# A change to a kernel

A Trainium2 kernel in Tile. Each change is traced through the code before it is run; then its result is given, and at the end why.

## The inputs

From the reference program:

~~~python
D_MODEL = 1024
BATCH = 1
SEQ = 256
DEPTH = 2
HEAD_DIM = 64
ROPE_THETA = 10000.0
Q_BLOCK = 128
LN_EPS = 1e-5
A_HEADS = 4
A_KV_RANK = 128
A_IDX_HEADS = 4
A_IDX_DIM = 64
A_TOPK_MAX = 256
B_HEADS = 4
B_BLOCK = 256
B_TOPK_BLOCKS = 3
C_HEADS = 8
C_KV_HEADS = 2
C_WINDOW = 128
N_BRANCH = 3
A_W = A_HEADS * HEAD_DIM
B_W = B_HEADS * HEAD_DIM
C_W = C_HEADS * HEAD_DIM
MIX_W = A_W + B_W + C_W
IN_SIZES = (A_W, A_KV_RANK, A_IDX_HEADS * A_IDX_DIM, A_IDX_DIM, A_IDX_HEADS,
            B_W, B_W, B_W,
            C_W, C_KV_HEADS * HEAD_DIM, C_KV_HEADS * HEAD_DIM,
            N_BRANCH * D_MODEL)
N_IN = sum(IN_SIZES)
N_EXPERTS = 16
N_GROUPS = 4
EXPERTS_PER_GROUP = N_EXPERTS // N_GROUPS
TOP_K = 2
D_EXPERT = 512
DN_ALPHA = (2 * DEPTH) ** 0.25
DN_BETA = (8 * DEPTH) ** -0.25
kernel_name = "hybrid_dsa_moba_swa_groupmoe_deepnorm"
_drawn_inputs = setup_inputs
def setup_inputs(seed: int = 0) -> dict:
    key = jax.random.key(seed)
    ks = jax.random.split(key, 20)
    nrm = lambda k, shape, scale: jax.random.normal(k, shape, jnp.float32) * scale
    w_branch = jnp.concatenate([
        nrm(ks[5], (DEPTH, A_W, D_MODEL), A_W ** -0.5),
        nrm(ks[6], (DEPTH, B_W, D_MODEL), B_W ** -0.5),
        nrm(ks[7], (DEPTH, C_W, D_MODEL), C_W ** -0.5)], axis=1)
    return {
        "x": nrm(ks[0], (BATCH, SEQ, D_MODEL), 1.0),
        "w_in": nrm(ks[1], (DEPTH, D_MODEL, N_IN), D_MODEL ** -0.5),
        "a_w_uk": nrm(ks[2], (DEPTH, A_KV_RANK, HEAD_DIM), A_KV_RANK ** -0.5),
        "a_w_uv": nrm(ks[3], (DEPTH, A_KV_RANK, HEAD_DIM), A_KV_RANK ** -0.5),
        "c_sinks": nrm(ks[4], (DEPTH, C_HEADS), 1.0),
        "w_branch": w_branch,
        "w_o": nrm(ks[8], (DEPTH, D_MODEL, D_MODEL), D_MODEL ** -0.5 * DN_BETA),
        "ln1_g": 1.0 + nrm(ks[9], (DEPTH, D_MODEL), 0.01),
        "ln1_b": nrm(ks[10], (DEPTH, D_MODEL), 0.01),
        "router_w": nrm(ks[11], (D_MODEL, N_EXPERTS), D_MODEL ** -0.5),
        "router_b": nrm(ks[12], (N_EXPERTS,), 0.01),
        "moe_w_gate": nrm(ks[13], (DEPTH, N_EXPERTS, D_MODEL, D_EXPERT), D_MODEL ** -0.5),
        "moe_w_up": nrm(ks[14], (DEPTH, N_EXPERTS, D_MODEL, D_EXPERT), D_MODEL ** -0.5),
        "moe_w_down": nrm(ks[15], (DEPTH, N_EXPERTS, D_EXPERT, D_MODEL), D_EXPERT ** -0.5 * DN_BETA),
        "ln2_g": 1.0 + nrm(ks[16], (DEPTH, D_MODEL), 0.01),
        "ln2_b": nrm(ks[17], (DEPTH, D_MODEL), 0.01),
    }
def setup_inputs(seed=0):
    import zlib
    import numpy as np
    out = dict(_drawn_inputs(seed))
    spreads = {}
    factors = {'c_sinks': 8.0, 'ln2_g': 2.929, 'ln2_b': 3.213}
    for name, (base, spread) in spreads.items():
        noise = np.random.default_rng([zlib.crc32(name.encode()), seed]).standard_normal(out[name].shape)
        drawn = base * np.exp(spread * noise) if base else spread * noise
        out[name] = __import__('jax').numpy.asarray(drawn.astype(out[name].dtype))
    for name, factor in factors.items():
        out[name] = (out[name] * factor).astype(out[name].dtype)
    return out
~~~

## The kernel

This version passes the check below. Parts that the changes do not touch are left out, as marked.

~~~python
# ... lines 1 to 5 stand in the diff
from concourse import mybir
from concourse._compat import with_exitstack
F32 = mybir.dt.float32
F32R = mybir.dt.float32r
I32 = mybir.dt.int32
AF = mybir.ActivationFunctionType
OP = mybir.AluOpType
AX = mybir.AxisListType
D = 1024
S = 256
T = 2
KD = D // 128
DEPTH = 2
HD = 64
NE = 16
DE = 512
CAP = 64
ALPHA = (2 * DEPTH) ** 0.25
EPS = 1e-5
NEG = -1.0e30
# ... lines 26 to 32 stand in the diff
          ("tri01", 128), ("upper", 128), ("cos", 128), ("sin", 128), ("iota", 64), ("rev4", 4),
          ("iota16", 16), ("nhalf", 1)]
CO = {}
_c = 0
# ... lines 37 to 40 left out
def make_consts():
# ... lines 42 to 60 left out
    put("iota", np.broadcast_to(np.arange(1, 65), (128, 64)))
    put("rev4", np.broadcast_to(4 - np.arange(4), (128, 4)))
    put("iota16", np.broadcast_to(np.arange(16), (128, 16)))
    put("nhalf", np.full((128, 1), -0.5))
    return c
# ... lines 66 to 72 stand in the diff
    big = ctx.enter_context(tc.tile_pool(name="big", bufs=nslots))
    wk = ctx.enter_context(tc.tile_pool(name="wk", bufs=nwork))
    sm = ctx.enter_context(tc.tile_pool(name="sm", bufs=2))
    pp = ctx.enter_context(tc.tile_pool(name="pp", bufs=1, space=bass.MemoryType.PSUM))
    ctx.enter_context(tc.manual_schedule())
    held = {"w": 0, "o": 0}
    target = {"o": 14}
    def slot(shape, dt, name, kind="o"):
        held[kind] += 1
        assert held["w"] + held["o"] <= nslots, (name, held)
        return big.tile(shape, dt, tag="s", name=name)
    def drop(n=1, kind="o"):
        held[kind] -= n
    def work(shape=(128, 512), dt=F32, name="wt"):
        return wk.tile(list(shape), dt, tag="w", name=name)
    def small(cols, name, dt=F32, p=128):
        return sm.tile([p, cols], dt, tag=name, name=name)
    def pmm(name="pm"):
        return pp.tile([128, 512], F32, tag="mm", name=name, bufs=4)
    def psc(name="ps"):
        return pp.tile([128, 512], F32, tag="sc", name=name, bufs=2)
    def ptp(name="pt"):
        return pp.tile([128, 512], F32, tag="tp", name=name, bufs=2)
# ... lines 96 to 121 left out
    def load_one():
        key, src, shape = loads[nxt[0]]
        nxt[0] += 1
        t = slot(shape, F32, "w_" + "_".join(map(str, key)), kind="w")
        nc.sync.dma_start(t, src)
        loaded[key] = t
    def pump():
        while nxt[0] < len(loads) and held["w"] < nslots - target["o"]:
            load_one()
    def get(key):
        while key not in loaded:
            load_one()
        return loaded.pop(key)
# ... lines 135 to 162 stand in the diff
    ident = cc("ident")
# ... lines 164 to 170 stand in the diff
            V.tensor_tensor(lo, src, hi.bitcast(F32), op=OP.subtract)
# ... lines 172 to 181 stand in the diff
        V.tensor_scalar(rs, mv[:, 1:2], EPS, None, op0=OP.add)
# ... lines 183 to 201 stand in the diff
        xh = slot([128, KD, S], F32R, "xh")
        xl = slot([128, KD, S], F32R, "xl")
        qk1 = slot([128, 8, S], F32, "qk1")
        qk2 = slot([128, 8, S], F32, "qk2")
        misc = slot([128, 2048], F32, "misc")
        oo = []
        th = []
        IQ, IK, QA, KA, CK = 0, 2, 3, 5, 6
# ... lines 210 to 212 left out
        am = misc[:, 1280:1664]
        iw = small(8, "iw").rearrange("p (t h) -> p t h", t=T)
        for j in range(4):
            p = ptp()
# ... lines 217 to 223 stand in the diff
        stages = [(c, q) for c in range(15) for q in range(4)]
        raw = {}
        staged = {}
        def stage(i):
# ... lines 228 to 238 left out
        def rope(dst, p, nh, t, dup=None):
            a, b = work(), work()
            n = nh * HD
            V.tensor_tensor(a[:, :n].rearrange("p (h d) -> p h d", h=nh), p.rearrange("p (h d) -> p h d", h=nh),
                            cosv[:, t, None, :].to_broadcast([128, nh, HD]), op=OP.mult)
            pv = p.rearrange("p (h s d) -> p h s d", h=nh, s=2)
            V.tensor_tensor(b[:, :n].rearrange("p (h s d) -> p h s d", h=nh, s=2), pv[:, :, ::-1, :],
                            sinv[:, t, None, :].rearrange("p o (s d) -> p o s d", s=2).to_broadcast([128, nh, 2, 32]),
                            op=OP.mult)
# ... lines 248 to 276 stand in the diff
            msk = cc("tri") if qb == 0 else cst[:, CO["zero"]:CO["zero"] + 256]
            for half in range(2):
                p = psc()
                r = slice(64 * half, 64 * half + 64)
                for j in range(2):
                    PE.matmul(p[:, nk * j:nk * j + nk], qk1[r, IQ + j, 128 * qb:128 * qb + 128],
                              qk1[r, IK, 0:nk], start=True, stop=True)
                r = work()
                A.activation(r[:, :2 * nk], p[:, :2 * nk], AF.Relu)
                for j in range(2):
# ... lines 287 to 293 stand in the diff
            amk = am[:, 0:128] if qb == 0 else am[:, 128:384]
            c01 = cc("tri01") if qb == 0 else cst[:, CO["one"]:CO["one"] + 256]
            for r in range(TOPK // 8):
# ... lines 297 to 321 stand in the diff
                PE.matmul(p[:, 128 * t:128 * t + 128], act[:, 128 * t:128 * t + 128],
                          uv[:, l].rearrange("p a d -> p (a d)"), start=True, stop=True)
# ... lines 324 to 365 stand in the diff
                for j, (q, k, msk, vc, snk, op_) in enumerate(heads):
                    PE.matmul(p[:, nk * j:nk * j + nk], q[rows_, 128 * qb:128 * qb + 128], k[rows_, 0:nk],
                              start=True, stop=True)
                sh = work(name="sc")
                mx = small(4, "mxu")
                for j, (q, k, msk, vc, snk, op_) in enumerate(heads):
                    V.tensor_tensor_reduce(sh[:, nk * j:nk * j + nk], p[:, nk * j:nk * j + nk], msk, 1.0,
                                           GONE if snk is None else sink8[:, l, snk + half:snk + half + 1],
                                           OP.add, OP.max, mx[:, j:j + 1])
# ... lines 375 to 398 stand in the diff
                for j in range(4):
                    PE.transpose(p2[:, 128 * j:128 * j + 128], s[half][:, 128 * j:128 * j + 128], ident)
# ... lines 401 to 407 stand in the diff
                for b in range(nb_):
                    for half in range(2):
                        c = vc[half]
                        PE.matmul(p3[64 * half:64 * half + 64, 128 * j:128 * j + 128], vt[:, b, c:c + 64],
                                  pts[half][:, nk * j + 128 * b:nk * j + 128 * b + 128],
                                  start=(b == 0), stop=(b == nb_ - 1))
            o0 = heads[0][5]
            if not oo:
                oo.extend(slot([128, KD, S], F32R, nm) for nm in ("oh", "ol"))
# ... lines 417 to 423 stand in the diff
        def heads_b(qb):
            m = cc("tri") if qb == 0 else cst[:, CO["zero"]:CO["zero"] + 256]
            return [(qk2[:, BQ + j], qk2[:, BK + j], m, (128 * j, 128 * j + 64), None, 2 + j) for j in range(2)]
        def heads_c(qb):
# ... lines 428 to 495 stand in the diff
            if i + LA < len(stages):
                stage(i + LA)
            nm, j = chunks[c]
            hl, n = staged.pop(i)
            if nm == "br":
                lh, ll = oo
            elif nm == "wo":
                lh, ll = mh, ml
            else:
                lh, ll = xh, xl
            first = q == 0 if nm != "br" else q < 3
            last = q == 3 if nm != "br" else q != 2
            if first:
                pa[c] = [pmm(), pmm()]
            for kk in range(2):
                k = 2 * q + kk
                for t in range(T):
                    ts = slice(128 * t, 128 * t + 128)
                    o = pa[c][t][:, :n]
                    PE.matmul(o, lh[:, k, ts], hl[:, 0, kk, :n], start=(first and kk == 0), stop=False)
# ... lines 516 to 521 stand in the diff
            ps = pa.pop(c)
            if nm == "in" and c < 5:
                pm[c] = ps
                done.add(c)
            elif nm == "in":
                g = c - 5
                if g % 2 == 0:
                    th.append(slot([128, 2, T, 512], F32, f"th{g // 2}"))
                for t in range(T):
                    A.activation(th[g // 2][:, g % 2, t], ps[t], AF.Tanh, scale=0.5)
            elif nm == "br":
                b = {0: 0, 1: 1, 3: 2}[q]
                g = 3 * j + b
                for t in range(T):
                    m = work(name="mg")
                    V.scalar_tensor_tensor(m, th[g // 2][:, g % 2, t], 1.0, ps[t], op0=OP.add, op1=OP.mult)
                    if b == 0:
                        mg[t] = m
                    else:
                        V.tensor_tensor(mg[t], mg[t], m, op=OP.add)
                if b == 2:
                    if j == 0:
# ... lines 544 to 578 stand in the diff
            for k in range(KD):
                PE.matmul(lg[:, NE * t:NE * t + NE], xT[t][k // 4][:, 128 * (k % 4):128 * (k % 4) + 128], rw[:, k],
                          start=(k == 0), stop=(k == KD - 1))
        xh = slot([128, T, KD, 128], F32R, "x1h")
        xl = slot([128, T, KD, 128], F32R, "x1l")
        sel = small(32, "sel")
# ... lines 585 to 591 stand in the diff
                        rb[:, None, :].to_broadcast([128, T, NE]), op=OP.add)
        s4 = sel.rearrange("p (g q) -> p g q", q=4)
        hi, lo = small(16, "hi"), small(16, "lo")
# ... lines 595 to 597 left out
        gs, g2, g3 = small(8, "gs"), small(8, "g2"), small(8, "g3")
# ... lines 599 to 601 left out
        V.tensor_tensor(g2, g2, g3, op=OP.max)
        V.tensor_tensor(gs, gs, g2, op=OP.add)
        gm = small(2, "gm")
        gs3, g23 = (z.rearrange("p (t g) -> p t g", t=T) for z in (gs, g2))
        V.tensor_reduce(gm, gs3, axis=AX.X, op=OP.max)
        V.tensor_tensor(g23, gs3, gm[:, :, None].to_broadcast([128, T, 4]), op=OP.is_equal)
        V.tensor_tensor(g23, g23, cc("rev4")[:, None, :].to_broadcast([128, T, 4]), op=OP.mult)
        V.tensor_reduce(gm, g23, axis=AX.X, op=OP.max)
# ... lines 610 to 619 left out
        V.tensor_scalar(msk, msk, GONE, None, op0=OP.is_equal)
# ... lines 621 to 628 left out
        comb = small(32, "comb")
        ssum = small(2, "ssum")
        V.tensor_tensor(comb, aff, msk, op=OP.mult)
        c3 = comb.rearrange("p (t e) -> p t e", t=T)
        V.tensor_reduce(ssum, c3, axis=AX.X, op=OP.add)
        V.reciprocal(ssum, ssum)
        V.tensor_tensor(c3, c3, ssum[:, :, None].to_broadcast([128, T, NE]), op=OP.mult)
        pos = small(32, "pos")
        V.scalar_tensor_tensor(pos, pc[:, 0:32], 1.0, msk, op0=OP.add, op1=OP.mult)
        fl = small(1, "fl", p=1)
# ... lines 639 to 654 stand in the diff
            for j in range(4):
                p = ptp()
                for kk in range(2):
# ... lines 658 to 682 stand in the diff
            y = ys.pop(p)
            for t in range(T):
                for h in range(2):
# ... lines 686 to 693 stand in the diff
                ws = [get((l, nm, 2 * p + a, hf)) for a in range(2)]
                for kk in range(4):
                    for a in range(2):
# ... lines 697 to 702 stand in the diff
            with tc.If(flag > 0):
                cov = small(32, "cov")
                ec, ce, o1, o2 = small(1, "ec"), small(2, "ce"), small(16, "o1"), small(16, "o2")
                xs, ht = [work(), work()], [work(), work()]
                ws = [work() for _ in range(4)]
                pg, pu = [pmm(), pmm()], [pmm(), pmm()]
                pt, po = [ptp(), ptp()], [psc(), psc()]
                V.scalar_tensor_tensor(cov, pos, float(cap), comb, op0=OP.is_gt, op1=OP.mult)
                V.memset(ec, 0.0)
                with tc.For_i(0, NE, 1) as e:
# ... lines 713 to 730 left out
                    for t in range(T):
# ... lines 732 to 736 left out
                        for k in range(4):
                            PE.transpose(pt[t][:, 128 * k:128 * k + 128], b[:, 128 * k:128 * k + 128], ident)
                        A.activation(ht[t], pt[t], AF.Copy, scale=0.5)
                    for n in range(2):
                        for k in range(4):
                            w = ws[k]
                            nc.sync.dma_start(w, moe_w_down[l].rearrange("e (p k) f -> e p k f", k=4)
                                              [bass.ds(e, 1), :, k, 512 * n:512 * n + 512]
                                              .rearrange("o p f -> p (o f)"))
# ... lines 746 to 752 stand in the diff
            up_("g", p, pg)
            a = work(name="tg")
            A.activation(a, pg, AF.Tanh, scale=0.5)
            V.scalar_tensor_tensor(a, a, 1.0, pg, op0=OP.add, op1=OP.mult)
            up_("u", p, pu)
            he = work(name="he")
# ... lines 759 to 775 stand in the diff
            pT = ptp()
            for k in range(4):
                PE.transpose(pT[:, 128 * k:128 * k + 128], he[:, 128 * k:128 * k + 128], ident)
            ht = work(name="ht")
            A.copy(ht, pT)
            pd = [pmm(), pmm()]
            for hf in range(2):
                ws = [get((l, "d", 2 * p + a, hf)) for a in range(2)]
                for kk in range(2):
                    k = 2 * hf + kk
                    for n in range(2):
                        for a in range(2):
                            PE.matmul(pd[n][64 * a:64 * a + 64], ht[:, 128 * k + 64 * a:128 * k + 64 * a + 64],
                                      ws[a][:, kk, 512 * n:512 * n + 512], start=(k == 0), stop=(k == 3))
                if p == 7:
                    target["o"] = 14
                put(2)
# ... lines 793 to 820 stand in the diff
        a = np.ascontiguousarray(inputs[name])
        arrays[f"in_{name}_dram"] = a
        args.append(nc.dram_tensor(f"in_{name}_dram", a.shape, mybir.dt.from_np(a.dtype), kind="ExternalInput").ap())
    for i, (shape, dtype) in enumerate(_OUTS):
        args.append(nc.dram_tensor(f"out_{i}_dram", shape, mybir.dt.from_np(np.dtype(dtype)),
# ... lines 826 to 830 left out
~~~

## The check

Each version is built for the chip and then run in the instruction-level simulator with its race detector on. The run must end, and the outputs must be finite and agree with the reference within bounds. A version can fail by a data race, a semaphore race, a deadlock, NaN or inf, wrong values, a read of memory that it has not written, or a refusal by the build. The simulator fills memory that was never written with NaN and refuses most reads of bytes that still belong to an earlier tile. Tile gives a tile its slot at its first write; tiles of one tag take their slots in the order in which the code first writes them, while other ready work may be reordered; a deadlock over slots is found when the kernel is built. The race detector takes semaphore waits and drains, with what follows from them, as order. Queue order serves between TensorE's matmuls and transposes, except in the row-tile case below; on another engine it does not order a compute instruction's write after an earlier compute instruction's read, whatever the distance. It also counts as data races, when nothing orders them, two engines on one PSUM bank and 32-partition quadrant, reads included; two matmuls from different row tiles of one tiling mode into one bank and quadrant; and two Pool instructions in which different Q7 cores both read or both write the same 16 partitions, the cores being counted from each operand's start partition. A wait on an engine's compute instruction covers its earlier compute instructions. Most reads of SBUF or PSUM bytes last written under another tensor's name are refused, padding included.

## Change 1, to the kernel above

~~~diff
--- before.py
+++ after.py
@@ -1,5 +1,6 @@
 import math
 from contextlib import ExitStack
+from functools import partial
 import numpy as np
 import concourse.bass as bass
 import concourse.tile as tile
@@ -26,7 +27,7 @@
 GONE = -3.0e38
 FAR = 3.0e38
 TOPK = 64
-NIN = 5316
+RATE = 0.8
 QKV_CHUNKS = [(384, 708), (0, 384), (708, 1220), (1220, 1732), (1732, 2244)]
 GATE0 = 2244
 CONSTS = [("ident", 128), ("zero", 128), ("tri", 128), ("prev", 128), ("tri2", 128), ("one", 128),
@@ -66,7 +67,7 @@
 @with_exitstack
 def kernel_body(ctx: ExitStack, tc: tile.TileContext, x, w_in, a_w_uk, a_w_uv, c_sinks, w_branch,
                       w_o, ln1_g, ln1_b, router_w, router_b, moe_w_gate, moe_w_up, moe_w_down,
-                      ln2_g, ln2_b, consts, out, depth=DEPTH, cap=CAP, nslots=21, nwork=12):
+                      ln2_g, ln2_b, consts, out, depth=DEPTH, cap=CAP, nslots=23, nwork=12):
     nc = tc.nc
     V, A, G, PE = nc.vector, nc.scalar, nc.gpsimd, nc.tensor
     cpool = ctx.enter_context(tc.tile_pool(name="cpool", bufs=1))
@@ -135,28 +136,31 @@
     def put(n=1):
         drop(n, "w")
         pump()
-    xt = slot([128, T, D], F32, "xt")
+    xt = [slot([128, T, D], F32, "xt")]
     xr = x[0].rearrange("(t p) d -> p t d", p=128)
     cst = cpool.tile([128, NCONST], F32, name="cst")
+    nc.scalar.dma_start(cst[:, :128], consts[:, :128])
     for t in range(T):
-        nc.sync.dma_start(xt[:, t], xr[:, t])
-    nc.scalar.dma_start(cst, consts)
-    pump()
-    rows = cpool.tile([8, D], F32, name="rows")
-    for l in range(DEPTH):
-        for j, r in enumerate((ln1_g, ln1_b, ln2_g, ln2_b)):
-            nc.scalar.dma_start(rows[4 * l + j:4 * l + j + 1, :], r[l:l + 1, :])
+        nc.sync.dma_start(xt[0][:, t], xr[:, t])
+    load_one()
+    load_one()
+    nc.sync.dma_start(cst[:, 128:], consts[:, 128:])
+    load_one()
+    load_one()
+    rows = cpool.tile([64, 128], F32, name="rows")
+    for j, r in enumerate((ln1_g, ln1_b, ln2_g, ln2_b)):
+        nc.sync.dma_start(rows[16 * j:16 * j + 16, :], r.rearrange("l (c d) -> (l c) d", c=8))
     sinks = cpool.tile([128, DEPTH, 8], F32, name="sinks")
-    nc.scalar.dma_start(sinks, bass.AP(tensor=c_sinks.tensor, offset=c_sinks.offset,
+    nc.sync.dma_start(sinks, bass.AP(tensor=c_sinks.tensor, offset=c_sinks.offset,
                                        ap=[[0, 128], [1, DEPTH * 8]]))
     rb = cpool.tile([128, NE], F32, name="rb")
-    nc.scalar.dma_start(rb, bass.AP(tensor=router_b.tensor, offset=router_b.offset, ap=[[0, 128], [1, NE]]))
+    nc.sync.dma_start(rb, bass.AP(tensor=router_b.tensor, offset=router_b.offset, ap=[[0, 128], [1, NE]]))
     rw = cpool.tile([128, KD, NE], F32, name="rw")
-    nc.scalar.dma_start(rw, router_w.rearrange("(k p) e -> p k e", p=128))
+    nc.sync.dma_start(rw, router_w.rearrange("(k p) e -> p k e", p=128))
     uv = cpool.tile([128, DEPTH, 2, HD], F32, name="uv")
     for l in range(DEPTH):
-        nc.scalar.dma_start(uv[:, l, 0, :], a_w_uk[l])
-        nc.scalar.dma_start(uv[:, l, 1, :], a_w_uv[l])
+        nc.sync.dma_start(uv[:, l, 0, :], a_w_uk[l])
+        nc.sync.dma_start(uv[:, l, 1, :], a_w_uv[l])
     def cc(name, n=None, p=128):
         w = dict(CONSTS)[name] if n is None else n
         return cst[:p, CO[name]:CO[name] + w]
@@ -164,7 +168,8 @@
     cosv = cc("cos").rearrange("p (t d) -> p t d", t=T)
     sinv = cc("sin").rearrange("p (t d) -> p t d", t=T)
     sink8 = cpool.tile([128, DEPTH, 8], F32, name="sink8")
-    V.tensor_scalar(sink8, sinks, 8.0, None, op0=OP.mult)
+    G.tensor_scalar(sink8, sinks, 8.0, None, op0=OP.mult)
+    pump()
     def split(hi, lo, src, scale=None):
         if scale is None:
             A.copy(hi, src)
@@ -172,10 +177,9 @@
         else:
             A.activation(hi, src, AF.Copy, scale=scale)
             V.scalar_tensor_tensor(lo, src, scale, hi.bitcast(F32), op0=OP.mult, op1=OP.subtract)
-    def layer_norm(t, r0):
-        st = small(12, "bn")
-        for h in range(2):
-            V.bn_stats(st[:, 6 * h:6 * h + 6], xt[:, t, 512 * h:512 * h + 512])
+    def ln_stats(st, t, h):
+        V.bn_stats(st[:, 6 * h:6 * h + 6], xt[0][:, t, 512 * h:512 * h + 512])
+    def ln_scale(st):
         mv = small(2, "mv")
         V.bn_aggr(mv, st)
         rs = small(1, "rs")
@@ -183,19 +187,20 @@
         rstd = small(1, "rstd")
         G.tensor_tensor(rstd, rs, cc("nhalf"), op=OP.pow)
         return mv, rstd
-    def ln_rows(r, mk):
+    def ln_rows(j, l, mk):
         res = []
         for h in range(2):
             p = mk()
-            PE.matmul(p, ident[0:8, r:r + 1].to_broadcast([8, 128]), rows[:, 512 * h:512 * h + 512],
-                      start=True, stop=True)
+            for c in range(4):
+                r = 16 * j + 8 * l + 4 * h + c
+                PE.matmul(p[:, 128 * c:128 * c + 128], ident[0:64, r:r + 1].to_broadcast([64, 128]), rows,
+                          start=True, stop=True)
             res.append(p)
         return res
-    def ln_apply(t, mv, rstd, gp, bp):
-        for h in range(2):
-            s = xt[:, t, 512 * h:512 * h + 512]
-            V.scalar_tensor_tensor(s, s, mv[:, 0:1], gp[h], op0=OP.subtract, op1=OP.mult)
-            V.scalar_tensor_tensor(s, s, rstd, bp[h], op0=OP.mult, op1=OP.add)
+    def ln_apply(t, h, mv, rstd, gp, bp):
+        s = xt[0][:, t, 512 * h:512 * h + 512]
+        V.scalar_tensor_tensor(s, s, mv[:, 0:1], gp[h], op0=OP.subtract, op1=OP.mult)
+        V.scalar_tensor_tensor(s, s, rstd, bp[h], op0=OP.mult, op1=OP.add)
     def mixer(l):
         target["o"] = 14
         pump()
@@ -217,7 +222,7 @@
             for kk in range(2):
                 for t in range(T):
                     PE.transpose(p[:, 256 * kk + 128 * t:256 * kk + 128 * t + 128],
-                                 xt[:, t, 128 * (2 * j + kk):128 * (2 * j + kk) + 128], ident)
+                                 xt[0][:, t, 128 * (2 * j + kk):128 * (2 * j + kk) + 128], ident)
             split(xh[:, 2 * j:2 * j + 2].rearrange("p k t -> p (k t)"),
                   xl[:, 2 * j:2 * j + 2].rearrange("p k t -> p (k t)"), p)
         chunks = [("in", i) for i in range(11)] + [("br", 0), ("br", 1), ("wo", 0), ("wo", 1)]
@@ -248,29 +253,30 @@
             av, bv = (z[:, :n].rearrange("p (h d) -> p h d", h=nh) for z in (a, b))
             if dup:
                 av, bv = (z[:, :, None, :].to_broadcast([128, nh, dup, HD]) for z in (av, bv))
-                V.tensor_tensor(dst.rearrange("p (h u d) -> p h u d", h=nh, u=dup), av, bv, op=OP.add)
+                G.tensor_tensor(dst.rearrange("p (h u d) -> p h u d", h=nh, u=dup), av, bv, op=OP.add)
             else:
-                V.tensor_tensor(dst.rearrange("p (h d) -> p h d", h=nh), av, bv, op=OP.add)
+                G.tensor_tensor(dst.rearrange("p (h d) -> p h d", h=nh), av, bv, op=OP.add)
         def to_heads(dst, toks, n):
-            for j in range(0, n, 2):
-                m = min(2, n - j)
-                p = ptp()
-                for i in range(m):
-                    for t in range(T):
-                        PE.transpose(p[:, 256 * i + 128 * t:256 * i + 128 * t + 128],
-                                     toks[t][:, 128 * (j + i):128 * (j + i) + 128], ident)
-                A.copy(dst[:, j:j + m].rearrange("p k t -> p (k t)"), p[:, :256 * m])
+            p = ptp()
+            for i in range(n):
+                for t in range(T):
+                    PE.transpose(p[:, 256 * i + 128 * t:256 * i + 128 * t + 128],
+                                 toks[t][:, 128 * i:128 * i + 128], ident)
+            A.copy(dst.rearrange("p k t -> p (k t)"), p[:, :256 * n])
         pm = {}
         def prep0():
             tk = [work(), work()]
             for t in range(T):
                 p = pm[0][t]
                 rope(tk[t][:, 0:256], p[:, 0:256], 4, t)
+                V.tensor_copy(iw[:, t], p[:, 320:324])
+                yield .7, 1
                 rope(tk[t][:, 256:384], p[:, 256:320], 1, t, dup=2)
-                V.tensor_copy(iw[:, t], p[:, 320:324])
-                yield
-            to_heads(qk1[:, IQ:IQ + 3], tk, 3)
-            yield
+                yield .4, 1
+            yield 0, 1
+            to_heads(qk1[:, IQ:IQ + 2], tk, 2)
+            to_heads(qk1[:, IK:IK + 1], [z[:, 256:384] for z in tk], 1)
+            yield 0, 2
         def index(qb):
             nk = 128 * (qb + 1)
             acc = sco[:, 0:128] if qb == 0 else sco[:, 128:384]
@@ -287,7 +293,7 @@
                     h = 2 * j + half
                     V.scalar_tensor_tensor(acc, r[:, nk * j:nk * j + nk], iw[:, qb, h:h + 1],
                                            msk if h == 0 else acc, op0=OP.mult, op1=OP.add)
-                yield
+                yield .4 * (qb + 1), 1
         def topk(qb):
             nk = 128 * (qb + 1)
             acc = sco[:, 0:128] if qb == 0 else sco[:, 128:384]
@@ -297,25 +303,25 @@
                 mx = small(8, "mx")
                 V.max(mx, acc)
                 V.match_replace(acc, mx, acc, GONE)
-                yield
+                yield .4 + .35 * qb, 1
             V.scalar_tensor_tensor(amk, acc, GONE, c01, op0=OP.is_equal, op1=OP.mult)
             V.tensor_scalar(amk, amk, -NEG, NEG, op0=OP.mult, op1=OP.add)
-            yield
+            yield .4, 2
         def prep1():
             tk = [work(), work()]
             for t in range(T):
                 p = pm[1][t]
+                A.copy(tk[t][:, 256:384], p[:, 256:384])
                 rope(tk[t][:, 0:256], p[:, 0:256], 4, t)
-                V.tensor_copy(tk[t][:, 256:384], p[:, 256:384])
-                yield
-            to_heads(qk1[:, QA:QA + 2], tk, 2)
-            yield
+                yield .7, 1
             act = work()
             p = ptp()
             for t in range(T):
                 PE.transpose(p[:, 128 * t:128 * t + 128], tk[t][:, 256:384], ident)
             A.copy(act[:, :256], p[:, :256])
-            yield
+            yield 0, 1
+            to_heads(qk1[:, QA:QA + 2], tk, 2)
+            yield 0, 1
             p = ptp()
             ka = work()
             for t in range(T):
@@ -324,42 +330,47 @@
             for t in range(T):
                 rope(ka[:, 128 * t:128 * t + 128], p[:, 128 * t:128 * t + 64], 1, t, dup=2)
                 A.copy(vt[:, t, 384:448], p[:, 128 * t + 64:128 * t + 128])
-            yield
+            yield .8, 3
             to_heads(qk1[:, KA:KA + 1], [ka[:, 0:128], ka[:, 128:256]], 1)
-            yield
+            yield 0, 1
         def prep2():
             tk = [work(), work()]
-            for t in range(T):
-                rope(tk[t], pm[2][t], 8, t)
-                yield
+            for j in range(2):
+                for t in range(T):
+                    rope(tk[t][:, 256 * j:256 * j + 256], pm[2][t][:, 256 * j:256 * j + 256], 4, t)
+                    yield .7, 1
+            yield 0, 1
             to_heads(qk2[:, BQ:BQ + 2], tk, 2)
-            yield
+            yield 0, 1
             to_heads(qk2[:, BK:BK + 2], [z[:, 256:512] for z in tk], 2)
-            yield
+            yield 0, 1
         def prep3():
             tk = [work(), work()]
             for t in range(T):
                 A.copy(vt[:, t, 0:256], pm[3][t][:, 0:256])
                 rope(tk[t][:, 0:256], pm[3][t][:, 256:512], 4, t)
-                yield
+                yield .7, 1
+            yield 0, 1
             to_heads(qk2[:, CQ:CQ + 2], tk, 2)
-            yield
+            yield 0, 1
         def prep4():
             tk = [work(), work()]
             for t in range(T):
                 p = pm[4][t]
-                rope(tk[t][:, 0:256], p[:, 0:256], 4, t)
                 rope(tk[t][:, 256:512], p[:, 256:384], 2, t, dup=2)
                 A.copy(vt[:, t, 256:384], p[:, 384:512])
-                yield
+                yield .4, 1
+                rope(tk[t][:, 0:256], p[:, 0:256], 4, t)
+                yield .7, 1
+            to_heads(qk1[:, CK:CK + 2], [z[:, 256:512] for z in tk], 2)
+            yield 0, 1
             to_heads(qk2[:, CQ + 2:CQ + 4], tk, 2)
-            yield
-            to_heads(qk1[:, CK:CK + 2], [z[:, 256:512] for z in tk], 2)
-            yield
+            yield 0, 2
         def unit(qb, heads):
             nk = 128 * (qb + 1)
             n = len(heads)
-            s, rc = [], []
+            s, su, es = [], [], [None, None]
+            h0 = heads[0][4]
             for half in range(2):
                 p = psc()
                 rows_ = slice(64 * half, 64 * half + 64)
@@ -375,24 +386,24 @@
                 nb = small(4, "nb")
                 V.tensor_scalar(nb[:, :n], mx[:, :n], -0.125, None, op0=OP.mult)
                 s.append(sh)
-                su = small(4, "su")
+                su.append(small(4, f"su{half}"))
                 for j in range(n):
                     A.activation(sh[:, nk * j:nk * j + nk], sh[:, nk * j:nk * j + nk], AF.Exp, bias=nb[:, j:j + 1],
-                                 scale=0.125, accum_out=su[:, j:j + 1])
-                h0 = heads[0][4]
+                                 scale=0.125, accum_out=su[half][:, j:j + 1])
                 if h0 is not None:
-                    es = small(4, "es")
-                    V.tensor_tensor(es[:, :n], sinks.rearrange("p l (j s) -> p l j s", s=2)[:, l, h0 // 2:h0 // 2 + n, half],
+                    es[half] = small(4, f"es{half}")
+                    V.tensor_tensor(es[half][:, :n],
+                                    sinks.rearrange("p l (j s) -> p l j s", s=2)[:, l, h0 // 2:h0 // 2 + n, half],
                                     nb[:, :n], op=OP.add)
-                    A.activation(es[:, :n], es[:, :n], AF.Exp)
-                yield
+                    A.activation(es[half][:, :n], es[half][:, :n], AF.Exp)
+                yield .8, 1 + half
+            for half in range(2):
                 if h0 is not None:
-                    V.tensor_tensor(su[:, :n], su[:, :n], es[:, :n], op=OP.add)
-                V.reciprocal(su[:, :n], su[:, :n])
-                for j in range(n):
-                    V.tensor_scalar(sh[:, nk * j:nk * j + nk], sh[:, nk * j:nk * j + nk], su[:, j:j + 1], None,
-                                    op0=OP.mult)
-            yield
+                    V.tensor_tensor(su[half][:, :n], su[half][:, :n], es[half][:, :n], op=OP.add)
+                V.reciprocal(su[half][:, :n], su[half][:, :n])
+                sv = s[half][:, :nk * n].rearrange("p (j k) -> p j k", j=n)
+                G.tensor_tensor(sv, sv, su[half][:, :n, None].to_broadcast([128, n, nk]), op=OP.mult)
+                yield .2, 1 + half
             pts = []
             for half in range(2):
                 p2 = ptp()
@@ -401,7 +412,7 @@
                 pt = work(name="pT")
                 A.copy(pt, p2)
                 pts.append(pt)
-            yield
+                yield 0, 1 + half
             p3 = ptp()
             nb_ = nk // 128
             for j, (q, k, msk, vc, snk, op_) in enumerate(heads):
@@ -417,7 +428,7 @@
             oh, ol = oo
             split(oh[:, o0:o0 + n, 128 * qb:128 * qb + 128], ol[:, o0:o0 + n, 128 * qb:128 * qb + 128],
                   p3[:, :128 * n].rearrange("p (j t) -> p j t", j=n))
-            yield
+            yield .5, 1
         def heads_a(qb):
             m = am[:, 0:128] if qb == 0 else am[:, 128:384]
             return [(qk1[:, QA + j], qk1[:, KA], m, (384, 384), None, j) for j in range(2)]
@@ -428,68 +439,68 @@
             m = cc("tri") if qb == 0 else cst[:, CO["prev"]:CO["prev"] + 256]
             return [(qk2[:, CQ + j], qk1[:, CK + j // 2], m, (256 + 64 * (j // 2),) * 2, 2 * j, 4 + j)
                     for j in range(4)]
-        def units():
-            return [unit(1, heads_b(1)), unit(0, heads_c(0)), unit(1, heads_c(1)[:2]), unit(1, heads_c(1)[2:]),
-                    unit(0, heads_a(0) + heads_b(0)), unit(1, heads_a(1))]
-        def seq(*gens):
-            for g in gens:
-                yield from g
-        def pipe(gens, depth=3):
-            live = []
-            gens = list(gens)
-            while gens or live:
-                if gens and len(live) < depth:
-                    live.insert(0, gens.pop(0))
-                for g in reversed(list(live)):
-                    try:
-                        next(g)
-                    except StopIteration:
-                        live.remove(g)
-                    yield
         done = set()
-        def main_tasks():
-            yield 0, prep0()
-            yield 0, seq(index(0), index(1), mark("index"))
-            for c, f in ((1, prep1), (2, prep2), (3, prep3), (4, prep4)):
-                yield c, f()
-            u = units()
-            yield 4, pipe(u[:4], 2)
-            yield "topk", pipe(u[4:], 2)
-        def side_tasks():
-            yield "index", topk(0)
-            yield "index", seq(topk(1), mark("topk"))
         def mark(what):
             done.add(what)
             return
             yield
+        def seq(*gens):
+            for g in gens:
+                yield from g
         class Track:
             def __init__(self, tasks):
-                self.tasks = list(tasks)
-            def step(self):
-                while self.tasks:
+                self.tasks, self.at = list(tasks), 0
+            def step(self, now):
+                while self.tasks and self.at <= now:
                     need, g = self.tasks[0]
                     if need not in done:
-                        return False
+                        return None
                     try:
-                        next(g)
-                        return True
+                        cost, gap = next(g)
+                        self.at = now + gap
+                        return cost
                     except StopIteration:
                         self.tasks.pop(0)
-                return False
-        tracks = [Track(main_tasks()), Track(side_tasks())]
-        def fill():
-            return any([t.step() for t in tracks])
+                return None
+        us = [(3, unit(1, heads_b(1))), (4, unit(0, heads_c(0))), (4, unit(1, heads_c(1)[:2])),
+              (4, unit(1, heads_c(1)[2:])), ("topk", unit(0, heads_a(0) + heads_b(0))),
+              ("topk", unit(1, heads_a(1)))]
+        tracks = [Track([(0, prep0()), (0, seq(index(0), index(1), mark("index"))), (1, prep1()), (2, prep2()),
+                         (3, prep3()), (4, prep4())]),
+                  Track(us[0::2]), Track(us[1::2]),
+                  Track([("index", topk(0)), ("index", seq(topk(1), mark("topk")))])]
+        clock = [0, 0.0]
+        def fill(rate=RATE):
+            clock[0] += 1
+            clock[1] = min(clock[1] + rate, 1.0)
+            for t in tracks:
+                if clock[1] > 0:
+                    c = t.step(clock[0])
+                    clock[1] -= c or 0
         LA = 2
+        late = [0]
+        later = {}
         for i in range(LA):
             stage(i)
         pa = {}
         mg = {}
+        st, gb = [], []
+        def merged(mg, j, h2, mh, ml):
+            p = ptp()
+            for kk in range(2):
+                for t in range(T):
+                    PE.transpose(p[:, 256 * kk + 128 * t:256 * kk + 128 * t + 128],
+                                 mg[t][:, 128 * (2 * h2 + kk):128 * (2 * h2 + kk) + 128], ident)
+            k0 = 4 * j + 2 * h2
+            split(mh[:, k0:k0 + 2].rearrange("p k t -> p (k t)"),
+                  ml[:, k0:k0 + 2].rearrange("p k t -> p (k t)"), p, scale=0.5)
         mh = ml = None
         for i, (c, q) in enumerate(stages):
             if c == 11 and q == 0:
-                while fill():
-                    pass
-                assert not any(t.tasks for t in tracks)
+                while any(t.tasks for t in tracks):
+                    fill(9.0)
+                    late[0] += 1
+                print("late steps", late)
                 drop(2 + 2 + 1)
                 target["o"] = 11
                 pump()
@@ -516,6 +527,8 @@
                     PE.matmul(o, ll[:, k, ts], hl[:, 0, kk, :n], start=False, stop=False)
                     PE.matmul(o, lh[:, k, ts], hl[:, 1, kk, :n], start=False, stop=(last and kk == 1))
                 fill()
+                for f in later.pop((i, kk), ()):
+                    f()
             drop()
             if not last:
                 continue
@@ -544,35 +557,37 @@
                         mh = slot([128, KD, S], F32R, "mh")
                         ml = slot([128, KD, S], F32R, "ml")
                     for h2 in range(2):
-                        p = ptp()
-                        for kk in range(2):
-                            for t in range(T):
-                                PE.transpose(p[:, 256 * kk + 128 * t:256 * kk + 128 * t + 128],
-                                             mg[t][:, 128 * (2 * h2 + kk):128 * (2 * h2 + kk) + 128], ident)
-                        k0 = 4 * j + 2 * h2
-                        split(mh[:, k0:k0 + 2].rearrange("p k t -> p (k t)"),
-                              ml[:, k0:k0 + 2].rearrange("p k t -> p (k t)"), p, scale=0.5)
+                        later.setdefault((i + 2, h2), []).append(partial(merged, mg, j, h2, mh, ml))
+                    mg = {}
                     if j == 1:
                         drop(2 + 3)
                         target["o"] = 6
                         pump()
             else:
                 for t in range(T):
-                    s = xt[:, t, 512 * j:512 * j + 512]
+                    s = xt[0][:, t, 512 * j:512 * j + 512]
                     V.scalar_tensor_tensor(s, s, ALPHA, ps[t], op0=OP.mult, op1=OP.add)
+                    if j == 0:
+                        st.append(small(12, f"bn{t}"))
+                    ln_stats(st[t], t, j)
+                if j == 0:
+                    later[(i + 1, 1)] = [lambda: gb.append(ln_rows(0, l, psc))]
+                    later[(i + 2, 1)] = [lambda: gb.append(ln_rows(1, l, ptp))]
         drop(2)
-        st = [layer_norm(t, 4 * l) for t in range(T)]
-        gp, bp = ln_rows(4 * l, psc), ln_rows(4 * l + 1, ptp)
+        sc = [ln_scale(st[t]) for t in range(T)]
         for t in range(T):
-            ln_apply(t, *st[t], gp, bp)
+            for h in range(2):
+                ln_apply(t, h, *sc[t], *gb)
     def moe(l):
+        target["o"] = 3
+        pump()
         xT = [[work() for _ in range(2)] for _ in range(T)]
         lg = pmm()
         for t in range(T):
             for j in range(2):
                 p = ptp()
                 for kk in range(4):
-                    PE.transpose(p[:, 128 * kk:128 * kk + 128], xt[:, t, 128 * (4 * j + kk):128 * (4 * j + kk) + 128],
+                    PE.transpose(p[:, 128 * kk:128 * kk + 128], xt[0][:, t, 128 * (4 * j + kk):128 * (4 * j + kk) + 128],
                                  ident)
                 (A.copy if j else V.tensor_copy)(xT[t][j], p)
         for t in range(T):
@@ -585,7 +600,7 @@
         aff = small(32, "aff")
         A.activation(aff, lg[:, :32], AF.Exp, scale=-1.0)
         for t in range(T):
-            A.copy(xh[:, t].rearrange("p k q -> p q k"), xt[:, t].rearrange("p (q k) -> p q k", k=KD))
+            A.copy(xh[:, t].rearrange("p k q -> p q k"), xt[0][:, t].rearrange("p (q k) -> p q k", k=KD))
         V.tensor_scalar(aff, aff, 1.0, None, op0=OP.add)
         V.reciprocal(aff, aff)
         V.tensor_tensor(sel.rearrange("p (t e) -> p t e", t=T), aff.rearrange("p (t e) -> p t e", t=T),
@@ -639,16 +654,18 @@
         V.tensor_reduce(fl, pc[0:1, 32:48], axis=AX.X, op=OP.max)
         fi = small(1, "fi", dt=I32, p=1)
         V.tensor_scalar(fi, fl, float(cap), None, op0=OP.is_gt)
-        Sx = slot([128, T, NE, 64], F32R, "Sx")
+        for t in range(T):
+            V.tensor_tensor(xl[:, t].rearrange("p k q -> p q k"), xt[0][:, t].rearrange("p (q k) -> p q k", k=KD),
+                            xh[:, t].rearrange("p k q -> p q k").bitcast(F32), op=OP.subtract)
+        drop()
+        xt[0] = None
+        Sx = {}
         def onehot(q):
-            V.tensor_tensor(Sx[:, :, 4 * q:4 * q + 4].rearrange("p t e s -> p t e s"),
-                            cc("iota")[:, None, None, :].to_broadcast([128, T, 4, 64]),
+            Sx[q] = work((128, T, 4, 64), F32R, name="Sx")
+            V.tensor_tensor(Sx[q], cc("iota")[:, None, None, :].to_broadcast([128, T, 4, 64]),
                             pos.rearrange("p (t e) -> p t e", t=T)[:, :, 4 * q:4 * q + 4, None].to_broadcast([128, T, 4, 64]),
                             op=OP.is_equal)
         onehot(0)
-        for t in range(T):
-            V.tensor_tensor(xl[:, t].rearrange("p k q -> p q k"), xt[:, t].rearrange("p (q k) -> p q k", k=KD),
-                            xh[:, t].rearrange("p k q -> p q k").bitcast(F32), op=OP.subtract)
         xe = {}
         def gather(q):
             xe[q] = slot([128, KD, 256], F32, "xe")
@@ -658,25 +675,28 @@
                     k = 2 * j + kk
                     o = p[:, 256 * kk:256 * kk + 256]
                     for t in range(T):
-                        r = Sx[:, t, 4 * q:4 * q + 4].rearrange("p e s -> p (e s)")
+                        r = Sx[q][:, t].rearrange("p e s -> p (e s)")
                         PE.matmul(o, xh[:, t, k], r, start=(t == 0), stop=False)
                         PE.matmul(o, xl[:, t, k], r, start=False, stop=(t == T - 1))
                 A.copy(xe[q][:, 2 * j:2 * j + 2].rearrange("p k s -> p (k s)"), p)
         gather(0)
-        for q in range(1, 4):
-            onehot(q)
-        for t in range(T):
-            V.tensor_scalar(xt[:, t], xt[:, t], ALPHA, None, op0=OP.mult)
-        pcs = ptp()
-        for p in range(NE // 2):
-            for t in range(T):
-                PE.matmul(pcs[:, 16 * p:16 * p + 16],
-                          Sx[:, t, 2 * p:2 * p + 2].rearrange("p e s -> p (e s)").bitcast(F32),
-                          comb[:, NE * t:NE * t + NE], start=(t == 0), stop=(t == T - 1))
-        cs = small(8, "cs")
-        V.tensor_scalar(cs[0:64], pcs[0:64, 0:128:18], 0.5, None, op0=OP.mult)
-        V.tensor_scalar(cs[64:128], pcs[64:128, 1:128:18], 0.5, None, op0=OP.mult)
-        ys = {}
+        def slot_weights(p):
+            pcs = ptp()
+            for a in range(2):
+                for t in range(T):
+                    PE.matmul(pcs[64 * a:64 * a + 64, 0:1], Sx[p // 2][:, t, 2 * (p % 2) + a].bitcast(F32),
+                              comb[:, NE * t + 2 * p + a:NE * t + 2 * p + a + 1], start=(t == 0), stop=(t == T - 1))
+            cs = small(1, "cs")
+            V.tensor_scalar(cs, pcs[:, 0:1], 0.5, None, op0=OP.mult)
+            return cs
+        def accumulator():
+            xt[0] = slot([128, T, D], F32, "acc")
+            for t in range(T):
+                a = xt[0][:, t].rearrange("p (q k) -> p q k", k=KD)
+                h, lo_ = (z[:, t].rearrange("p k q -> p q k").bitcast(F32) for z in (xh, xl))
+                V.tensor_tensor(a, h, lo_, op=OP.add)
+                V.tensor_scalar(xt[0][:, t], xt[0][:, t], ALPHA, None, op0=OP.mult)
+        ys, st2 = {}, []
         sts = {}
         def scatter(p):
             st = sts.pop(p)
@@ -686,8 +706,12 @@
                     o = psc()
                     PE.matmul(o, st[:, 128 * t:128 * t + 128], y[h][0], start=True, stop=False)
                     PE.matmul(o, st[:, 128 * t:128 * t + 128], y[h][1], start=False, stop=True)
-                    s = xt[:, t, 512 * h:512 * h + 512]
+                    s = xt[0][:, t, 512 * h:512 * h + 512]
                     V.tensor_tensor(s, s, o, op=OP.add)
+                    if p == 7:
+                        if h == 0:
+                            st2.append(small(12, f"bn{t}"))
+                        ln_stats(st2[t], t, h)
         def up_(nm, p, o):
             q = p // 2
             for hf in range(2):
@@ -697,6 +721,8 @@
                         c0 = 64 * (2 * (p % 2) + a)
                         PE.matmul(o[64 * a:64 * a + 64], xe[q][:, 4 * hf + kk, c0:c0 + 64], ws[a][:, kk],
                                   start=(hf == 0 and kk == 0), stop=(hf == 1 and kk == 3))
+                if p == 0:
+                    target["o"] = 4
                 put(2)
         def over():
             flag = nc.values_load(fi[0:1, 0:1], min_val=0, max_val=1)
@@ -746,7 +772,7 @@
                             for t in range(T):
                                 PE.matmul(po[t], ht[t][:, 128 * k:128 * k + 128], w, start=(k == 0), stop=(k == 3))
                         for t in range(T):
-                            s = xt[:, t, 512 * n:512 * n + 512]
+                            s = xt[0][:, t, 512 * n:512 * n + 512]
                             V.scalar_tensor_tensor(s, po[t], ce[:, t:t + 1], s, op0=OP.mult, op1=OP.add)
         for p in range(NE // 2):
             pg, pu = pmm(), pmm()
@@ -759,17 +785,22 @@
             V.tensor_tensor(he.rearrange("p (k q) -> p q k", k=4), a.rearrange("p (q k) -> p q k", k=4),
                             pu.rearrange("p (q k) -> p q k", k=4), op=OP.mult)
             if p == 0:
+                target["o"] = 4
+                accumulator()
                 over()
             if p % 2 == 1:
                 drop()
                 if p < 7:
+                    onehot((p + 1) // 2)
                     gather((p + 1) // 2)
             if p > 0:
                 scatter(p - 1)
             pS = ptp()
             for t in range(T):
                 PE.transpose(pS[:, 128 * t:128 * t + 128],
-                             Sx[:, t, 2 * p:2 * p + 2].rearrange("p e s -> p (e s)").bitcast(F32), ident)
+                             Sx[p // 2][:, t, 2 * (p % 2):2 * (p % 2) + 2].rearrange("p e s -> p (e s)").bitcast(F32),
+                             ident)
+            cs = slot_weights(p)
             st = work(dt=F32R, name="st")
             A.copy(st[:, :256], pS[:, :256])
             sts[p] = st
@@ -793,28 +824,30 @@
             y = []
             for n in range(2):
                 yh, yl = work(dt=F32R, name="yh"), work(dt=F32R, name="yl")
-                A.activation(yh, pd[n], AF.Copy, scale=cs[:, p:p + 1])
-                V.scalar_tensor_tensor(yl, pd[n], cs[:, p:p + 1], yh.bitcast(F32), op0=OP.mult, op1=OP.subtract)
+                A.activation(yh, pd[n], AF.Copy, scale=cs)
+                V.scalar_tensor_tensor(yl, pd[n], cs, yh.bitcast(F32), op0=OP.mult, op1=OP.subtract)
                 y.append((yh, yl))
             ys[p] = y
         scatter(7)
-        drop(3)
-        st = [layer_norm(t, 4 * l + 2) for t in range(T)]
-        gp, bp = ln_rows(4 * l + 2, pmm), ln_rows(4 * l + 3, pmm)
+        drop(2)
+        sc = [ln_scale(st2[t]) for t in range(T)]
+        gb = ln_rows(2, l, pmm), ln_rows(3, l, pmm)
         for t in range(T):
-            ln_apply(t, *st[t], gp, bp)
+            for h in range(2):
+                ln_apply(t, h, *sc[t], *gb)
+                if l == depth - 1:
+                    nc.sync.dma_start(out[0].rearrange("(t p) d -> p t d", p=128)[:, t, 512 * h:512 * h + 512],
+                                      xt[0][:, t, 512 * h:512 * h + 512])
     for l in range(depth):
         mixer(l)
         moe(l)
-    for t in range(T):
-        nc.sync.dma_start(out[0].rearrange("(t p) d -> p t d", p=128)[:, t], xt[:, t])
 _INS = ['x', 'w_in', 'a_w_uk', 'a_w_uv', 'c_sinks', 'w_branch', 'w_o', 'ln1_g', 'ln1_b', 'router_w',
         'router_b', 'moe_w_gate', 'moe_w_up', 'moe_w_down', 'ln2_g', 'ln2_b']
 _OUTS = [((1, S, D), 'float32')]
 def kernel(**inputs):
     import concourse.bacc as _bacc
     from concourse.bass_utils import run_bass_kernel_spmd as _run
-    nc = _bacc.Bacc("TRN2", target_bir_lowering=False, num_devices=1)
+    nc = _bacc.Bacc("TRN2", target_bir_lowering=False, num_devices=1, dynamic_dma_scratch_size=1024)
     arrays, args = {}, []
     inputs = dict(inputs, consts=make_consts())
     for name in _INS + ['consts']:
~~~

### Trace

1. The hunks in order.
 - Constants: `NIN` goes, `RATE` comes. `nslots` goes from 21 to 23 (tag "s", 8 KiB a slot).
 - Prologue: `xt` becomes a one-element list; `cst` loads in two parts; `rows` becomes [64,128]; loads move to the sync queue; `sink8` moves to Pool.
 - Layer norm is split into `ln_stats`, `ln_scale`, `ln_apply(t, h)`; `ln_rows` issues four matmuls a bank.
 - `rope` adds on Pool; `to_heads` uses one PSUM tile per call; every `yield` now carries a cost and a gap.
 - `unit` normalises on Pool, with tags su0/su1 and es0/es1.
 - The scheduler becomes four tracks with a budget; the units get their own tracks with needs 3, 4 and "topk".
 - Merges and `ln_rows` calls are deferred through `later`.
 - The MoE part: `Sx` per quarter in tag "w", `xt` released and rebuilt by `accumulator`, `slot_weights` per pair, output DMA by halves. DMA scratch becomes 1024.

2. Space. Tag "s" grows by 2·8192 = 16384 B. `rows` falls from 4096 B to 512 B a partition. The Trainium skill's SBUF page gives a 16 KiB DMA scratch carveout; if the argument sets it to 1024, 15360 B come back. The net is about 2.5 KiB less, before a few hundred bytes of small tags. No growth problem shows.

3. `rows` indexing. `r.rearrange("l (c d) -> (l c) d", c=8)` puts layer l, chunk c at row 16j + 8l + c. `ln_rows` uses `r = 16 * j + 8 * l + 4 * h + c`: first 0, last 48+8+4+3 = 63. Contraction is over partitions 0–63 on both operands, so a single row tile writes each bank. The four groups have disjoint columns and each is complete before the next start. Correct.

4. Pool operands. `G.tensor_tensor(dst..., av, bv)` reads `a`, `b`, which are `work()` tiles in SBUF, and writes `tk` or `ka`. In `unit`, `sv` and `su` are SBUF. No Pool instruction added here touches PSUM, and all start at partition 0, so each core stays on its own partitions.

5. Deferred merges. br 0 ends at i = 47, so merges run at (49,0) and (49,1) and fill mh planes 0–3; wo 0 first reads plane 0 at i = 52. br 1 ends at i = 51, merges at (53,0) and (53,1) fill planes 4–7; i = 54 (q = 2) reads 4 and 5. Writes precede reads. `mg` is rebound to a new dict after the partials captured the old one. Work tiles live: 8 by i = 48, under 12. The `ln_rows` banks at (56,1) and (57,1) take both "sc" and both "tp" banks, and no printed line writes either tag again before `ln_apply`.

6. Scheduler, track 0. `fill()` runs twice per stage, so stage i makes fills 2i+1 and 2i+2. `done.add(c)` follows fill 8c+8: chunk 0 after 8, 1 after 16, 2 after 24, 3 after 32, 4 after 40. Does the budget ever hold track 0 back? The largest single cost is .8, and a step starts only with `clock[1] > 0`, so the balance stays above −.8 and the next +.8 makes it positive. Track 0 is thus limited by gaps and needs only (rounding aside).
 - Fills 9–12: `prep0` ropes; 13 empty; 14 `to_heads`, gap 2.
 - 16–19: index(0), index(1).
 - 20: mark, then `prep1` t = 0; 21: t = 1; 22: act; 23: QA; 24: ka, gap 3; 27: KA.
 - 28–31: `prep2` ropes; 32: `yield 0, 1`; 33: `to_heads(qk2[:, BQ:BQ + 2], tk, 2)`; 34: `to_heads(qk2[:, BK:BK + 2], ...)`.
 - 35–36: `prep3` ropes; 38: CQ. 41–44: `prep4` ropes; 45: CK; 46: CQ+2.

7. Do the four "mm" banks come free in time? pm[0] is last read at fill 12, before chunk 2's first matmul (ahead of fill 17). pm[1] at 21, before 25. pm[2] at 31, before 33. pm[3] at 36, before 41. pm[4] at 44, before 49. No cycle.

8. Track 1: is every operand of its first unit written before it starts? Its first task is `(3, unit(1, heads_b(1)))`. The need 3 only says that chunk 3's matmuls are done; it becomes true after fill 32. Formerly the units followed `prep4` in the same main track; that ordering is removed.
 At fill 32 track 0 costs 0. Tracks 1 and 2 are still blocked, and topk costs at most .4 + .35 = .75, so the balance after fill 32 is above −.75. At fill 33 it is above .05. Track 0 runs first and issues the BQ heads at cost 0. The balance is still positive, so track 1 steps with `at` = 0 and 3 in `done`.
 `unit` then issues `PE.matmul(p[...], q[rows_, ...], k[rows_, 0:nk], ...)` with q = `qk2[:, BQ + j]` and k = `qk2[:, BK + j]`, nk = 256. The write of `qk2[:, BK:BK + 2]` is issued only in fill 34.

9. Could something else have written those planes? `qk2` is a fresh `slot(...)` per layer; its printed writers are the `to_heads` calls of preps 2, 3 and 4. In layer 0, at fill 33, only the BQ planes have been written. The values of BQ and BK stand in left-out lines, but they are separate two-plane ranges of an eight-plane tile. Tile orders a read after earlier writes in the code, and here the write comes later; it would become a write after the read. So the matmul reads planes of `qk2` that hold either never-written bytes or the bytes of an earlier tile in that slot. It is fixed by issue order, not timing.

10. The same gap recurs: `(4, unit(0, heads_c(0)))` may start at fill 41, while `to_heads(qk1[:, CK:CK + 2], ...)` is at 45 and CQ+2 at 46. At most the budget delays it a fill or so. A second read before write follows.

11. MoE, briefly. `drop()` and `xt[0] = None` follow the last reads of the old `xt`; `accumulator()` rebuilds it from xh + xl before `over()` and the first `scatter`. `slot_weights` writes partitions 0–63 and 64–127 of column 0 and reads exactly that. Nothing earlier than step 8 turns up.

12. Forecast. The first fault met is the read of `qk2[:, BK + j]` at fill 33 of layer 0, one fill before its write, certain on every schedule. The simulator should refuse the read as unwritten or foreign bytes; NaN on the way is the lesser alternative.

Verdict before the run: it reads memory that it has not written, or goes out of bounds (chance of passing: 7 in 100).

### Result

The version read memory that it had not written, or went out of bounds.

~~~text
RuntimeError: Attempt to read data for sbuf tensor qk2_117 (id: 26) accessed memory that's potentially conflicting with
  - hl_395 (line 84, id: 66)
~~~

## Trying a fix

Steps 8 to 10 found this: `qk2_117` is the tile read early, and `hl_395` the tile of the same tag whose bytes it meets. The needs 3 and 4 must become marks set after `prep3` and `prep4`, which also cover the `vt` columns.

~~~diff
--- before.py
+++ after.py
@@ -463,9 +463,9 @@
                         self.tasks.pop(0)
                 return None
-        us = [(3, unit(1, heads_b(1))), (4, unit(0, heads_c(0))), (4, unit(1, heads_c(1)[:2])),
-              (4, unit(1, heads_c(1)[2:])), ("topk", unit(0, heads_a(0) + heads_b(0))),
+        us = [("prep3", unit(1, heads_b(1))), ("prep4", unit(0, heads_c(0))), ("prep4", unit(1, heads_c(1)[:2])),
+              ("prep4", unit(1, heads_c(1)[2:])), ("topk", unit(0, heads_a(0) + heads_b(0))),
               ("topk", unit(1, heads_a(1)))]
         tracks = [Track([(0, prep0()), (0, seq(index(0), index(1), mark("index"))), (1, prep1()), (2, prep2()),
-                         (3, prep3()), (4, prep4())]),
+                         (3, seq(prep3(), mark("prep3"))), (4, seq(prep4(), mark("prep4")))]),
                   Track(us[0::2]), Track(us[1::2]),
                   Track([("index", topk(0)), ("index", seq(topk(1), mark("topk")))])]
~~~

Track 0 runs in order, so each unit now follows every Q, K and `vt` write it reads; the "topk" units stand behind "prep4" units on both tracks. The marks fall near fills 39 and 48, before the draining loop at i = 44. Two units and one prep hold at most about ten of the twelve "w" tiles, and the "s" peak is unchanged. A hidden fault in the MoE part, which may not have run yet, is the main risk. Chance of passing: 85 in 100.

The patched version passed the check.

The run passed, which fits the cause; the patched version was not run on a chip. The patch cures the fault and keeps the four tracks. It gives up some overlap: the first unit waits for CQ, which it does not read. "The needs 3 and 4 must become marks" is too strong: flags set inside the preps, after the last write each unit reads, would also do. That run did not test the two marks separately.

## Why change 1 failed

The deciding rule is the check's: most reads of bytes last written under another tensor's name are refused, and this matmul's read of `qk2` is one of them. Tile orders a read after writes that stand earlier in the code, and cannot wait for one issued later.

Before the change, `main_tasks()` yielded `prep4` ahead of `yield 4, pipe(u[:4], 2)`, so one ordered list put every head write before the units.

A chip would be harmed (not run): by the code, the matmul is issued before its operand's write, so scores come from stale weight bytes.

The trace in hindsight. The forecast was right. Step 8 decided it, by comparing the need 3 with the fills at which BQ (33) and BK (34) are written, and a recount of the fills gives the same numbers. Step 5's 8 counts the merge's work tiles made from i = 44 to i = 48; four of them have had their last read by then, so fewer are live, and its conclusion stands. Step 9 rested on left-out lines for "separate two-plane ranges"; the result fits that reading. Its either-or about the bytes is settled: they belonged to another tile. Step 10's second fault, heads_c at fill 41 against CK at 45 and CQ+2 at 46, was never shown by a run of its own and is absent from the patched version, which waits for "prep4"; its remark on the budget delay was a guess. Step 2's space sum rested on an assumed meaning of the scratch argument.

To carry over. When a change moves consumers from a single ordered task list to tracks gated by flags, check that the last write of every operand is issued before the step of the consumer that first reads it. A flag set after an earlier producing stage does not ensure that.
